# A change to a kernel

A Trainium2 kernel in raw Bass. Each change is traced through the code before it is run; then its result is given, and at the end why.

## The inputs

From the reference program:

~~~python
D_MODEL = 1024
BATCH = 1
SEQ = 256
DEPTH = 1
GRID_W = 64
CTX_LEN = 256
RMS_EPS = 1e-6
SHORT_CONV = 3
D_HYENA = 512
HYENA_ORDER = 2
HYENA_EMB_BANDS = 16
HYENA_EMB_DIM = 1 + 2 * HYENA_EMB_BANDS
HYENA_FILTER_HIDDEN = 64
HYENA_DECAY_TARGET = 1e-2
HYENA_MIN_DECAY = math.log(HYENA_DECAY_TARGET) / 1.5
HYENA_MAX_DECAY = math.log(HYENA_DECAY_TARGET) / 0.3
MLSTM_HEADS = 4
MLSTM_HEAD_DIM = 128
D_MLSTM = MLSTM_HEADS * MLSTM_HEAD_DIM
MLSTM_CHUNK = 128
N_BRANCHES = 2
HY_COLS = (HYENA_ORDER + 1) * D_HYENA
ML_COLS = 4 * D_MLSTM
GATE_COLS = 4 * MLSTM_HEADS
MERGE_COLS = N_BRANCHES * D_MODEL
ML_START = HY_COLS
GATE_START = ML_START + ML_COLS
MERGE_START = GATE_START + GATE_COLS
D_IN_PROJ = MERGE_START + MERGE_COLS
N_EXPERTS = 16
EC_CAPACITY_FACTOR = 2
D_FF_EXPERT = 2 * D_MODEL
DEPTH_2 = 2
HEAD_DIM = 64
ATTN_GROUPS = ((128, 1), (512, 4), (2048, 16))
N_GROUPS = len(ATTN_GROUPS)
HEADS_PER_GROUP = 6
N_ATTN_HEADS = N_GROUPS * HEADS_PER_GROUP
def setup_inputs(seed=0):
    out = dict(first_inputs(seed))
    for name, value in second_inputs(seed + 1).items():
        if name != "x":
            out[name + "_2"] = value
    return out
def setup_inputs(seed=0):
    import zlib
    import numpy as np
    out = dict(_drawn_inputs(seed))
    spreads = {}
    factors = {'b_ada': 3.164,
     'norm_mix_g': 8.0,
     'norm_ffn_g': 38.953,
     'hy_f_b1': 8.0,
     'hy_f_w2': 2.803,
     'hy_f_b2': 7.081,
     'hy_f_w3': 2.897,
     'ml_norm_g': 64.0,
     'rel_bias_2': 8.0,
     'b_in_2': 8.0,
     'ctx': 8.0,
     'c_ctx': 8.0,
     'b_in': 4.856,
     'ml_conv': 8.0,
     'w_branch_ml': 2.889,
     'final_norm_g': 2.704}
    for name, (base, spread) in spreads.items():
        noise = np.random.default_rng([zlib.crc32(name.encode()), seed]).standard_normal(out[name].shape)
        drawn = base * np.exp(spread * noise) if base else spread * noise
        out[name] = __import__('jax').numpy.asarray(drawn.astype(out[name].dtype))
    for name, factor in factors.items():
        out[name] = (out[name] * factor).astype(out[name].dtype)
    return out
~~~

## The kernel

This version passes the check below. Parts that the changes do not touch are left out, as marked.

~~~python
from contextlib import ExitStack
import numpy as np
import concourse.bass as bass
from concourse import mybir
F32 = mybir.dt.float32
F32R = mybir.dt.float32r
ACT = mybir.ActivationFunctionType
ALU = mybir.AluOpType
AX = mybir.AxisListType
P = 128
T = 256
D = 1024
# ... lines 13 to 25 left out
EXPERTS, CAP, FF = 16, 32, 2048
# ... lines 27 to 48 left out
    def add(self, name, n, engines="V"):
        self.first[name] = len(self.engine)
        for i in range(n):
            e = engines[i % len(engines)]
            self.per[e] += 1
            self.engine.append(e)
            self.count.append(self.per[e])
# ... lines 56 to 67 left out
def norm_units(units, name, turned, early):
# ... lines 69 to 71 left out
    units.add(f"{name}.last", 1, "V")
    units.freed_before(units.at(name, early), units.at(f"{name}.last"))
# ... lines 74 to 112 left out
def plan_units():
# ... lines 114 to 157 left out
    u.add("cols", 1)
# ... lines 159 to 169 left out
    u.add("bc5", 2, "A")
# ... lines 171 to 177 left out
        u.add(f"brl{c}", 1)
    u.add("yo1", 2)
    u.add("brl3", 1)
    for c in range(4):
        u.add(f"brh{c}", 1)
    u.add("shiftrow", 1)
    u.add("out1", 3)
    u.add("h2T.0", 2, "A")
    u.add("out1.last", 1)
# ... lines 187 to 192 stand in the diff
def kernel_program(nc, a, k, out):
    U = plan_units()
    with ExitStack() as ctx:
        def sb(name, cols, rows=P):
            return ctx.enter_context(nc.sbuf_tensor(name + "_sb", [rows, cols], F32))
        def sem(name):
            return ctx.enter_context(nc.semaphore(name))
        bank = [ctx.enter_context(nc.psum_tensor(f"bank{i}", [P, 512], F32)) for i in range(8)]
        arena_r = {}
        with ExitStack() as places:
            def part_tensor(name, cols):
                return places.enter_context(nc.sbuf_tensor(name + "_parts", [P, cols], F32R))
# ... lines 205 to 218 left out
        sm = sb("sm", 640)
# ... lines 220 to 222 left out
        def region(off, *dims):
            n = int(np.prod(dims))
            v = arena[:, off:off + n]
            if len(dims) == 2:
                return v.rearrange("p (a b) -> p a b", a=dims[0])
            if len(dims) == 3:
                return v.rearrange("p (a b c) -> p a b c", a=dims[0], b=dims[1])
            if len(dims) == 4:
                return v.rearrange("p (a b c d) -> p a b c d", a=dims[0], b=dims[1], c=dims[2])
            return v
# ... lines 233 to 235 left out
        x3 = x[:].rearrange("p (t d) -> p t d", t=2)
# ... lines 237 to 285 left out
        fnorm = region(16048, D)
        acc = region(21552, 2, D)
        sgs = region(23616, 2, P)
        sgT = region(23872, T)
        xg = region(24128, KD, CAP)
        sact = region(24616, 512)
        hact = region(25128, 512)
        hTs = region(25640, 4, P)
        ysb = region(26152, T)
        affn = region(26408, 2, 16)
        rank = region(26440, 2, 2)
# ... lines 297 to 302 stand in the diff
        qka = region(0, 18, T)
        va = region(4608, 2, AH * AD)
        relB = region(6912, AH, T)
        qkr = region(11520, 16, T)
        vr = region(15616, 2, 2048)
        sc = region(19712, 9, P)
        vbias_a = region(19712, AH * AD)
        rm = region(20864, 2, 2, T)
        pT = region(22016, 9, P)
# ... lines 312 to 382 left out
        names = """x_landed ctx_landed pack_b_landed pack_ac_landed tables_landed sin1_landed sin2_landed w3_landed
# ... lines 384 to 386 left out
            y_spec z_folded half_dft_landed merged_ready bc_diag dve_step act_step var_ready sqrt_ready unit_done freed_act
            freed_dve rel_saved rel_ready moe_landed xn2_ready x1_ready aff_ready rank_ready sel_ready
            row_masked row_spread gathered slots_used xg_copied xg_scaled sg_copied hact a_read hT_evac
            sgT_evac y_evac scat_done acc_done lay_landed vr_landed ln1_landed ln2_landed hi_ready
            lo_ready x_hi out_saved y_ready exp_done x_done yr_ready sc_ready
# ... lines 392 to 394 left out
        expert_landed = [sem(f"expert{i}_landed") for i in range(XRING)]
# ... lines 396 to 418 left out
        def in_slots(c0, *last):
            first = len(slots)
            for i, (unit, j) in enumerate(last):
# ... lines 422 to 454 left out
        PER_EXPERT = 12
        N_POST = N_PRE + PER_EXPERT * EXPERTS
# ... lines 457 to 479 left out
        for l in range(DEPTH_2):
# ... lines 481 to 501 left out
            for i in range(2):
                add_chunks(("mixo", l), a["w_out_2"][l], 512 * i, 512, U.at(f"mixo{l}", 1) if i == 0 else U.at(f"mixo{l}.last"))
# ... lines 504 to 508 left out
            for i in range(NF // 2):
                src = a["w_ffn_down_2"][l][2 * P * i:2 * P * (i + 1)].rearrange("(k p) c -> p k c", p=P)
                add_half(("down", l), src, U.at(f"down{l}.last"), i < NF // 2 - 1)
# ... lines 512 to 531 left out
        def wait_emptied(eng, name, n=None):
            last = {}
# ... lines 534 to 544 left out
        def _(sp):
# ... lines 546 to 560 left out
            for n, (parts, last) in enumerate(slots):
                if n >= RING:
# ... lines 563 to 567 left out
                    sp.wait_ge(s["unit_done"], slots[n - RING][1] + 1)
                load(n, parts)
                if n == S_ADA[0, 1]:
                    sp.dma_start(win.rearrange("p a b c -> p (a b c)"), k["win"]).then_inc(s["win_landed"], 16)
                    sp.dma_start(x3, a["x"][0].rearrange("(t p) d -> p t d", p=P)).then_inc(s["x_landed"], 16)
                if n == S_KC:
                    sp.dma_start(ctxn, a["ctx"][0].rearrange("(t p) d -> p t d", p=P)).then_inc(s["ctx_landed"], 16)
            sp.wait_ge(s["unit_done"], U.at("brh3") + 1)
# ... lines 576 to 579 left out
            sp.wait_ge(s["unit_done"], U.at("out1", 1) + 1)
            expert_load(0, 3)
            expert_load(0, 4)
            sp.wait_ge(s["unit_done"], U.at("out1.last") + 1)
            for c in range(5, XRING):
                expert_load(0, c)
            with sp.Fori(0, EXPERTS - 2, 2) as e:
                for c in range(XRING, XRING + 2 * PER_EXPERT):
                    sp.wait_ge(s["slots_used"], e * PER_EXPERT + (c - XRING + 1))
                    expert_load(e + c // PER_EXPERT, c % PER_EXPERT, c)
            for c in range(XRING, 2 * PER_EXPERT):
                sp.wait_ge(s["slots_used"], (EXPERTS - 2) * PER_EXPERT + c - XRING + 1)
                expert_load(EXPERTS - 2 + c // PER_EXPERT, c % PER_EXPERT, c)
            for n, (src, _, _, _) in enumerate(halves):
                if n < RING:
                    sp.wait_ge(s["slots_used"], EXPERTS * PER_EXPERT - XRING + EXPERT_RING[n] + 1)
                elif halves[n - RING][3]:
                    sp.wait_ge(s["slots_used"], EXPERTS * PER_EXPERT + halves[n - RING][3])
                else:
                    sp.wait_ge(s["unit_done"], halves[n - RING][2] + 1)
                sp.dma_start(half(n)[0], src).then_inc(half_landed[n % RING], 16)
                for l in range(DEPTH_2):
                    i = n - half_at["va", l] - RING
                    if n == (RING - 1 if l == 0 else half_at["ff", 0] + RING + 3):
                        if l == 0:
                            sp.wait_ge(s["slots_used"], EXPERTS * PER_EXPERT)
# ... lines 606 to 624 left out
            for i in range(4):
                t, h = divmod(i, 2)
                sp.wait_ge(s["y_ready"], i + 1)
                sp.dma_start(out[0, t * P:(t + 1) * P, 512 * h:512 * h + 512],
                             x3[:, t, 512 * h:512 * h + 512]).then_inc(s["out_saved"], 16)
# ... lines 630 to 632 left out
        def _(pool):
# ... lines 634 to 643 left out
            pool.wait_ge(s["unit_done"], U.at("filt6", 1) + 1)
# ... lines 645 to 648 left out
            def low_parts(m0, m1):
                for m in range(m0, m1):
# ... lines 651 to 653 left out
                    for q in range(4):
                        c = slice(512 * q, 512 * q + 512)
# ... lines 656 to 659 left out
            pool.wait_ge(s["unit_done"], U.at("num3.1") + 1)
            for dst, src in ((ltmask.rearrange("p t s -> p (t s)"), k["ltmask"]), (iota, k["iota"]),
                             (w_router, a["w_router"][0].rearrange("(p k) c -> p k c", p=P)),
                             (fnorm, spread_row(a["final_norm_g"], 0, D))):
# ... lines 664 to 670 left out
        def _(act):
            A = nc.scalar
            chain = [0]
            def link(ins):
                chain[0] += 1
                ins.then_inc(s["act_step"], 1)
                act.wait_ge(s["act_step"], chain[0])
            def take(name, i=0):
                u = U.at(name, i)
                assert U.engine[u] == "A", name
                act.wait_ge(s["unit_done"], u + 1)
                return bank[u % 8]
# ... lines 683 to 701 left out
            def ada_row(batch, i):
                b = take(f"ada{batch}.{i}")
                if batch:
                    act.wait_ge(s["unit_done"], U.at(f"adacol{batch - 1}", 3) + 1)
# ... lines 706 to 758 left out
            act.dma_start(rel_table, relbuf.unsqueeze(1).broadcast_to([AH, P, 384])).then_inc(s["rel_saved"], 16)
# ... lines 760 to 767 left out
            act.wait_ge(s["unit_done"], U.at("filtK", 7) + 1)
# ... lines 769 to 827 left out
            for h in range(HEADS):
# ... lines 829 to 832 left out
                for t in range(2):
                    b = take(f"inter{h}.{t}")
                    if h:
                        act.wait_ge(s["freed_dve"], U.count[U.at(f"num{h - 1}.{t}")])
# ... lines 837 to 841 left out
            def turned_rows(o):
                b = take(f"uT{o}", 0)
                if o:
                    act.wait_ge(s["unit_done"], U.at("uf0", 3) + 1)
# ... lines 846 to 849 left out
            for name, dst in (("bc2", bc2), ("bc5", bc5)):
# ... lines 851 to 861 left out
                high_part(S_OUT + i)
            act.wait_ge(s["unit_done"], U.at("brl3") + 1)
            for i in range(2):
                high_part(N_PRE + i)
            for t in range(2):
                for i in range(2):
                    give(A.copy(hT3[:, 4 * i:4 * i + 4, t * P:(t + 1) * P],
                                take(f"h2T.{t}", i)[:].rearrange("p (k t) -> p k t", k=4)))
            root(3, sm[:, 8:10], sm[:, 4:6])
# ... lines 871 to 884 stand in the diff
                    act.wait_ge(half_landed[n % RING], 16 * (n // RING + 1))
                    A.copy(half(n, ring_r)[1], half(n)[0]).then_inc(s["hi_ready"], 1)
                high_made[0] = max(high_made[0], count)
            root(4, sm[:, 8:10], sm[:, 4:6])
            nroot = [4]
            folds = [0]
            def take2(name, i=0):
                high_parts(halves_by(name, i) + AHEAD)
                return take(name, i)
            def set_aside(name, i, c=None):
                high_parts(halves_by(name, 2 * i + 1) + AHEAD)
                for j in range(2):
                    u, n = U.at(name, 2 * i + j), folds[0]
                    folds[0] += 1
                    act.wait_ge(s["unit_done"], u + 1)
                    if n >= 3:
                        act.wait_ge(s["folded"], n - 2)
                    A.activation(spare[:, n % 3], bank[u % 8][:, T:2 * T], ACT.Identity,
                                 bias=0.0 if c is None else colC[:, c + j:c + j + 1]).then_inc(s["spared"], 1)
            def take_folded(name, i=0, c=None):
# ... lines 905 to 908 left out
                return bank[u % 8]
# ... lines 910 to 912 left out
            def high_x(name, t):
                for i in range(2):
                    u = U.at(f"{name}.{t}", i)
                    act.wait_ge(s["unit_done"], u + 1)
                    A.copy(hTp[i][:, :, 0, t * P:(t + 1) * P],
                           bank[u % 8][:].rearrange("p (k t) -> p k t", k=4)).then_inc(s["x_hi"], 1)
# ... lines 919 to 929 left out
            for l in range(DEPTH_2):
# ... lines 931 to 955 left out
                for i in range(8):
                    b = take_folded(f"gr{l}.{i}", 0, l * P + E_GG + 2 * i)
                    if i >= 2:
                        act.wait_ge(s["freed_dve"], U.count[U.at(f"yrT{l}.{i - 2}")])
# ... lines 960 to 963 left out
                high_parts(halves_by(f"mixo{l}.last") + AHEAD)
# ... lines 965 to 968 left out
                for i in range(2, NF // 2):
                    b = take_folded(f"ffg{l}.{i}")
                    if i < 4:
                        act.wait_ge(s["freed_dve"], U.count[U.at(f"ffun{l}", i - 2)])
                    else:
                        act.wait_ge(s["freed_dve"], U.count[U.at(f"ffu{l}.{i - 2}")])
                    give(A.activation(gtmp[:, i % 2], b[:], ACT.Silu))
                    set_aside(f"ffu{l}.{i}", 0)
                high_parts(halves_by(f"down{l}.last") + AHEAD)
                norm_parts(f"xT{l + 1}" if l < DEPTH_2 - 1 else None)
        @block.vector
        def _(dve):
            V = nc.vector
            chain = [0]
            def link(ins):
                chain[0] += 1
                ins.then_inc(s["dve_step"], 1)
                dve.wait_ge(s["dve_step"], chain[0])
            def take(name, i=0):
                u = U.at(name, i)
                assert U.engine[u] == "V", name
                dve.wait_ge(s["unit_done"], u + 1)
                return bank[u % 8]
            def give(ins):
                ins.then_inc(s["freed_dve"], 1)
            def tt(o, i0, i1, op=ALU.mult):
                return V.tensor_tensor(o, i0, i1, op)
            def stt(o, i0, sc, i1, op0, op1):
                return V.scalar_tensor_tensor(o, i0, sc, i1, op0, op1)
# ... lines 998 to 1001 left out
            dve.wait_ge(s["freed_dve"], U.count[U.at("pack_b")])
            dve.sem_inc(s["cols_ready"], 1)
            def sine_arg(b, col, dst, tmp):
# ... lines 1005 to 1007 left out
                link(V.tensor_scalar(tmp, dst, 1 / (2 * np.pi), magic, ALU.mult, ALU.add))
                link(V.tensor_scalar(tmp, tmp, -magic, None, ALU.add))
                link(stt(dst, tmp, -c1, dst, ALU.mult, ALU.add))
                link(stt(dst, tmp, -c2, dst, ALU.mult, ALU.add))
# ... lines 1012 to 1015 left out
            dve.sem_inc(s["sin_arg1"], 1)
            dve.sem_inc(s["freed_dve"], 1)
# ... lines 1018 to 1024 left out
            dve.sem_inc(s["sin_arg2"], 1)
            dve.sem_inc(s["freed_dve"], 1)
            bn = sm[:, 64:64 + 48].rearrange("p (t h c) -> p t h c", t=4, h=2)
            def mean_square(src3, t0, n):
                for t in range(n):
                    for h in range(2):
                        ins = V.bn_stats(bn[:, t0 + t, h], src3[:, t, h * 512:(h + 1) * 512])
                    link(ins)
                    link(V.bn_aggr(sm[:, 16 + 2 * (t0 + t):18 + 2 * (t0 + t)], bn[:, t0 + t].rearrange("p h c -> p (h c)")))
# ... lines 1034 to 1038 left out
            def ada_row(batch, i):
                b = take(f"ada{batch}.{i}")
                if batch:
                    dve.wait_ge(s["unit_done"], U.at(f"adacol{batch - 1}", 3) + 1)
# ... lines 1043 to 1053 left out
            mean_square(x3, 0, 2)
            variance(0)
            dve.sem_inc(s["var_ready"], 1)
            filter_products("filt3", 3, 3)
            inv_root(1, sm[:, 4:6], sm[:, 8:10], sm[:, 12:14])
            for t in range(2):
                ins = V.tensor_scalar(xn[:, t], x3[:, t], sm[:, 12 + t:13 + t], None, ALU.mult)
# ... lines 1061 to 1065 left out
            dve.wait_ge(s["freed_dve"], U.count[U.at("reltab")])
            dve.sem_inc(s["rel_ready"], 1)
            ada_row(0, 3)
            def ada_columns(batch):
# ... lines 1070 to 1073 left out
                dve.wait_ge(s["freed_dve"], U.count[U.at(f"adacol{batch}", 3)])
                link(tt(adaT[:, c0:c0 + 16], adaT[:, c0:c0 + 16], colA[:, c0:c0 + 16].unsqueeze(2).broadcast_to([P, 16, 2]), ALU.add))
            def make_diag(chunk, dst, signal):
                for d in range(8):
                    ins = V.tensor_scalar(dst[:, d], ident[:], adaT[:, 8 * chunk + d, 0:1], None, ALU.mult)
                ins.then_inc(signal, 1)
            def gains(g0, j, r0, gc):
                link(stt(gcol[:, g0:g0 + 8], adaT[:, r0:r0 + 8, j], 1.0, colA[:, gc:gc + 8], ALU.add, ALU.mult))
# ... lines 1082 to 1084 left out
            dve.sem_inc(s["m_ready"], 1)
            def modulate(name, dst3, g0, src, sh0=0):
                for i in range(4):
                    if U.engine[U.at(name, i)] == "V":
                        b = take(name, i)
                        for j in range(2):
                            d = 2 * i + j
                            ins = V.tensor_scalar(dst3[:, d], b[:, j * T:(j + 1) * T], gcol[:, g0 + d:g0 + d + 1],
                                                  adaT[:, sh0 + d, src:src + 1], ALU.mult, ALU.add)
# ... lines 1094 to 1098 left out
            dve.sem_inc(s["ctx_var"], 1)
            dve.wait_ge(s["ctx_sqrt"], 1)
            link(V.reciprocal(sm[:, 14:16], sm[:, 10:12]))
            for t in range(2):
                ins = V.tensor_scalar(ctxn[:, t], ctxn[:, t], sm[:, 14 + t:15 + t], None, ALU.mult)
# ... lines 1104 to 1117 left out
            dve.sem_inc(s["filt_sum"], 1)
# ... lines 1119 to 1140 left out
            for i in range(1, 8, 2):
                b = take("filtK", i)
                o, f, q = i // 4, (i // 2) % 2, i % 2
                give(V.tensor_scalar(filtK[:, o, q, f], b[:], dftw[:, f:f + 1], None, ALU.mult))
# ... lines 1145 to 1147 left out
            dve.wait_ge(s["unit_done"], U.at("kc", 1) + 1)
# ... lines 1149 to 1159 left out
            link(tt(gl[:, 0:64].rearrange("p (s c) -> p s c", s=4), b[:, 0:64].rearrange("p (s c) -> p s c", s=4),
                    b_rows[:, 512:528].unsqueeze(1).broadcast_to([P, 4, 16]), ALU.add))
            for d in range(2):
                link(V.tensor_scalar(nlf[:, :, d], G4[:, :, 2 * d + 1], -1.0, 0.0, ALU.mult, ALU.max))
                link(stt(wk[:, :, d], G4[:, :, 2 * d + 1], -1.0, G4[:, :, 2 * d + 1], ALU.mult, ALU.max))
            dve.sem_inc(s["softplus_arg"], 1)
            dve.sem_inc(s["freed_dve"], 1)
            dve.wait_ge(s["softplus_l"], 1)
            link(tt(gl[:, 64:96], gl[:, 64:96], gl[:, 96:128], ALU.add))
            dve.sem_inc(s["lf_ready"], 1)
# ... lines 1170 to 1175 left out
            dve.wait_ge(s["freed_dve"], U.count[U.at("crow", 1)])
            link(V.tensor_reduce(rsm[:, 0:2], rw(1).rearrange("p (d t) -> p d t", d=2), AX.X, ALU.max))
            link(V.tensor_scalar(rsm[:, 0:2], rsm[:, 0:2], 0.0, None, ALU.max))
            link(V.tensor_scalar(rsm[:, 2:4], rsm[:, 0:2], -1.0, None, ALU.mult))
            link(tt(rsm[:, 4:5], rsm[:, 0:1], rw(0)[:, T - 1:T], ALU.subtract))
            link(tt(rsm[:, 5:6], rsm[:, 1:2], rw(0)[:, T:T + 1], ALU.subtract))
            dve.sem_inc(s["w_row_arg"], 1)
            give(V.tensor_copy(rw(2), take("xrow", 0)[0:4, :]))
            give(V.tensor_copy(rw(3), take("xrow", 1)[0:4, :]))
            dve.wait_ge(s["freed_dve"], U.count[U.at("xrow", 1)])
# ... lines 1186 to 1189 left out
            dve.sem_inc(s["inter_arg"], 1)
            link(V.tensor_scalar(tri, tri, -BIG, BIG, ALU.mult, ALU.add))
# ... lines 1192 to 1195 left out
            dve.sem_inc(s["freed_dve"], 1)
# ... lines 1197 to 1199 left out
            for i in range(2):
                b = take("kcn", i)
                for d in range(2):
                    w0 = 48 + (d * 2 + i) * 4
                    ins = tt(kw[:, d, i].rearrange("p (h c) -> p h c", h=4), b[:].rearrange("p (h c) -> p h c", h=4),
                             mcols[:, w0:w0 + 4].unsqueeze(2).broadcast_to([P, 4, P]))
# ... lines 1206 to 1208 left out
            dve.wait_ge(s["unit_done"], U.at("state", 3) + 1)
# ... lines 1210 to 1214 left out
            b = take("cols")
            link(V.tensor_copy(mcols[:, 0:48], b[:, 0:48]))
            link(V.tensor_scalar(mcols[:, 16:32], mcols[:, 16:32], float(DH) ** -0.5, None, ALU.mult))
            dve.sem_inc(s["cols_ready"], 1)
            dve.sem_inc(s["freed_dve"], 1)
            def w_distance(h):
                b = take(f"mb{h}")
                if h >= 2:
                    dve.wait_ge(s["unit_done"], U.at(f"num{h - 2}.1") + 1)
                elif h == 0:
                    dve.wait_ge(s["unit_done"], U.at("hc", 3) + 1)
                for d in range(2):
                    for i in range(2):
                        c = (d * 2 + i) * 4 + h
                        ins = stt(W[:, h % 2, 2 * d + i], b[:, d * T:(d + 1) * T], mcols[:, c:c + 1], tri[:, d, i],
# ... lines 1230 to 1233 left out
                dve.sem_inc(s["w_arg"], 1)
                dve.sem_inc(s["freed_dve"], 1)
            for h in range(HEADS):
# ... lines 1237 to 1239 left out
                for d in range(2):
                    wd = W[:, h % 2, 2 * d:2 * d + 2].rearrange("p i t -> p (i t)")
                    ins = stt(wd, b[:], float(DH) ** -0.5, wd, ALU.mult, ALU.mult)
# ... lines 1243 to 1253 left out
            def spectrum(o):
                b = take(f"uT{o}", 1)
                if o:
                    dve.wait_ge(s["unit_done"], U.at("uf0", 3) + 1)
                give(V.tensor_copy(unat[:, 1], b[:]))
                if o:
# ... lines 1260 to 1262 left out
                    dve.wait_ge(s["unit_done"], U.at("yo0", 1) + 1)
                for f in range(2):
# ... lines 1265 to 1272 left out
                    dve.wait_ge(s["freed_dve"], U.count[U.at(f"uf{o}", 2 * f + 1)])
                dve.sem_inc(s["y_spec"], 1)
            spectrum(0)
            dve.wait_ge(s["freed_dve"], U.count[U.at("num3.1")])
            den = NUM[:, :, :, :, 128:129].rearrange("p t h d c -> p (t h d) c")[:, :, 0]
            dn = sm[:, 24:40]
            link(stt(dn, den, -1.0, den, ALU.mult, ALU.max))
# ... lines 1280 to 1285 left out
            link(tt(nv[:, :, 0:128], nv[:, :, 0:128], dn.unsqueeze(2).broadcast_to([P, 16, P])))
# ... lines 1287 to 1290 left out
            link(V.tensor_scalar(sm[:, 32:40], sm[:, 32:40], 1.0 / DH, EPS, ALU.mult, ALU.add))
            dve.sem_inc(s["var_ready"], 1)
            inv_root(2, sm[:, 32:40], sm[:, 40:48], sm[:, 48:56])
            link(tt(hm, hm, sm[:, 48:56].unsqueeze(2).broadcast_to([P, 8, P])))
            dve.sem_inc(s["hm_ready"], 1)
            terms = Utmp[:, 2].rearrange("p (c s t) -> p c s t", c=2, s=2)
            for i in range(2):
                b = take("yo0", i)[:].rearrange("p (c s t) -> p c s t", c=2, s=2)
                c = slice(2 * i, 2 * i + 2)
# ... lines 1300 to 1305 left out
                dve.wait_ge(s["freed_dve"], U.count[U.at("yo0", i)])
            for i in range(2):
                b = take("hT", i)
                for j in range(2):
                    h = 2 * i + j
                    ins = stt(YB[:, h], b[:, j * T:(j + 1) * T], colB[:, D_MLG + h:D_MLG + h + 1], oT[:, h], ALU.mult, ALU.mult)
# ... lines 1312 to 1319 left out
            for i in range(2):
                b = take("yo1", i)[:].rearrange("p (c s t) -> p c s t", c=2, s=2)
                c = slice(2 * i, 2 * i + 2)
# ... lines 1323 to 1330 left out
                dve.wait_ge(s["freed_dve"], U.count[U.at("yo1", i)])
# ... lines 1332 to 1334 left out
            for c in range(4):
# ... lines 1336 to 1341 left out
                dve.wait_ge(s["freed_dve"], U.count[U.at(f"brh{c}")])
# ... lines 1343 to 1345 left out
            link(tt(wg_router, w_router, gcol[:, 16:24].unsqueeze(2).broadcast_to([P, KD, 16])))
            dve.sem_inc(s["router_scaled"], 1)
            give(V.tensor_copy(shift_row, take("shiftrow")[:, 0:16]))
            wait_emptied(dve, "bc2")
            for i in range(4):
                n, t = divmod(i, 2)
                u = U.at("out1", i) if i < 3 else U.at("out1.last")
                b = take("out1", i) if i < 3 else take("out1.last")
                dve.wait_ge(s["freed_dve"], U.count[u] - 1)
                link(tt(mtmp[:, 2], b[:], bc2[:, 512 * n:512 * n + 512]))
                v = x3[:, t, 512 * n:512 * n + 512]
                give(tt(v, v, mtmp[:, 2], ALU.add))
# ... lines 1358 to 1373 stand in the diff
            link(ins)
            dve.sem_inc(s["freed_dve"], 1)
            link(V.tensor_reduce(sm[:, 24:26], affn, AX.X, ALU.max))
            link(tt(affn, affn, sm[:, 24:26].unsqueeze(2).broadcast_to([P, 2, 16]), ALU.subtract))
            dve.sem_inc(s["soft_arg"], 1)
            dve.wait_ge(s["aff_exp"], 1)
            link(V.tensor_reduce(sm[:, 26:28], affn, AX.X, ALU.add))
            link(V.reciprocal(sm[:, 28:30], sm[:, 26:28]))
            link(tt(affn, affn, sm[:, 28:30].unsqueeze(2).broadcast_to([P, 2, 16])))
            dve.sem_inc(s["aff_ready"], 1)
            give(V.tensor_copy(affT, take("affT")[0:16, 0:T]))
            dve.wait_ge(s["freed_dve"], U.count[U.at("affT")])
            def select(e):
                tt(aff1, affT, ident[0:16, bass.ds(e, 1)].broadcast_to([16, T])).then_inc(s["row_masked"], 1)
                dve.wait_ge(s["row_spread"], e + 1)
                row = bank[3][:, T:2 * T]
                for t in range(2):
                    own = affn[:, t, bass.ds(e, 1)]
                    V.tensor_scalar(rjunk[0][:, t], row, own, 0.0, ALU.is_gt, ALU.add, accum_out=rank[:, 0, t:t + 1])
                    ins = V.scalar_tensor_tensor(rjunk[1][:, t], row, own, ltmask[:, t], ALU.is_equal, ALU.mult,
# ... lines 1394 to 1398 left out
                for t in range(2):
                    ins = V.tensor_scalar(sel[:, t], iota, rank[:, 0, t:t + 1], sm[:, 12 + t:13 + t], ALU.is_equal, ALU.mult)
                ins.then_inc(s["sel_ready"], 1)
            def gathered_tokens(e):
                dve.wait_ge(s["gathered"], e + 1)
                got = bank[1][:, 0:T].rearrange("p (d c) -> p d c", d=KD)
                tt(xg, got, gcol[:, 16:24].unsqueeze(2).broadcast_to([P, KD, CAP])).then_inc(s["xg_scaled"], 1)
                dve.wait_ge(s["xg_scaled"], e + 1)
                tt(xg, xg, adaT[:, 24:32, 0:1].broadcast_to([P, KD, CAP]), ALU.add).then_inc(s["xg_copied"], 1)
            def gated_selection(e):
                dve.wait_ge(s["sel_ready"], e + 1)
                for t in range(2):
                    ins = V.tensor_scalar(sgs[:, t].rearrange("p (g c) -> p g c", g=4),
                                          iota.unsqueeze(1).broadcast_to([P, 4, CAP]),
                                          rank[:, 0, t:t + 1], affn[:, t, bass.ds(e, 1)], ALU.is_equal, ALU.mult)
# ... lines 1414 to 1417 left out
            V.memset(acc, 0.0).then_inc(s["acc_done"], 1)
            def expert(e, last=False):
                if not last:
                    select(e + 1)
                dve.wait_ge(s["slots_used"], e * PER_EXPERT + 8)
                dve.wait_ge(s["a_read"], e + 1)
                tt(hact, bank[1][:], sact).then_inc(s["hact"], 1)
                dve.wait_ge(s["sg_turned"], e + 1)
                V.tensor_copy(sgT, bank[3][:, 0:T]).then_inc(s["sgT_evac"], 1)
                if not last:
                    gated_selection(e + 1)
                dve.wait_ge(s["hT_turned"], e + 1)
                V.tensor_copy(hTs.rearrange("p c t -> p (c t)"), bank[2][:]).then_inc(s["hT_evac"], 1)
                if not last:
                    gathered_tokens(e + 1)
                if last:
                    dve.wait_ge(s["acc_done"], EXPERTS)
                    wait_emptied(dve, "bc5")
# ... lines 1436 to 1441 stand in the diff
                    return
                for n in range(4):
                    o = acc[:, :, n * T:(n + 1) * T]
                    ins = tt(o, bank[4 + n][:].rearrange("p (t d) -> p t d", t=2), o, ALU.add)
                ins.then_inc(s["acc_done"], 1)
# ... lines 1447 to 1471 stand in the diff
                def summed(i):
                    c, t = order[i]
                    b = held[c, t] = take(name, i) if i < 3 else take(f"{name}.last")
                    link(stt(b[:], x3[:, t, 512 * c:512 * c + 512], ALPHA, b[:], ALU.mult, ALU.add))
                    return V.bn_stats(bn[:, t, c], b[:])
                def normed(t, ins):
                    nonlocal signalled
                    link(ins)
                    link(V.bn_aggr(sm[:, 24 + 2 * t:26 + 2 * t], bn[:, t].rearrange("p h c -> p (h c)")))
                    dve.sem_inc(s["var_ready"], 1)
# ... lines 1482 to 1484 left out
                    for c in range(2):
                        b = held[c, t][:]
                        ins = stt(b, b, sm[:, 24 + 2 * t:25 + 2 * t], w[:, 0, 512 * c:512 * c + 512], ALU.subtract, ALU.mult)
                    link(ins)
                    inv_root(nroot[0], sm[:, 25 + 2 * t:26 + 2 * t], sm[:, 8 + t:9 + t], sm[:, 16 + t:17 + t])
                    for c in range(2):
                        ins = stt(x3[:, t, 512 * c:512 * c + 512], held[c, t][:], sm[:, 16 + t:17 + t],
                                  w[:, 1, 512 * c:512 * c + 512], ALU.mult, ALU.add)
# ... lines 1493 to 1495 left out
                        dve.sem_inc(s["freed_dve"], 1)
# ... lines 1497 to 1519 left out
            def fold(name, i, outs=None):
                b = bank[U.at(name, 2 * i) % 8]
                for j in range(2):
                    n, v = folds[0], bank[U.at(name, 2 * i + j) % 8]
# ... lines 1524 to 1529 left out
            def fold_first(name, i):
                b = fold(name, i)
                dve.sem_inc(s["freed_dve"], 1)
                return b
            for l in range(DEPTH_2):
# ... lines 1535 to 1543 left out
                for i in range(9):
                    fold(f"qka{l}", i, qka[:, 2 * i:2 * i + 2])
                    dve.sem_inc(s["freed_dve"], 2)
                def attention_out(j):
                    b = take(f"attn{l}.{j}")
                    for t in range(2):
                        ins = V.tensor_scalar(ya[:, t, j * AD:(j + 1) * AD], b[:, t * AD:(t + 1) * AD], sm[:, 62 + t:63 + t], None, ALU.mult)
                    give(ins)
                relg = relB.rearrange("p (g j) t -> p g j t", g=NG)
                for j in range(HPG):
                    b0, b1, b2 = (take(f"score{l}.{j}", i) for i in range(3))
                    if j:
                        dve.wait_ge(s["unit_done"], U.at(f"pT{l}.{j - 1}", 2) + 1)
                    else:
                        dve.wait_ge(s["freed_dve"], U.count[U.at(f"va{l}", 5)])
# ... lines 1559 to 1561 left out
                    give(stt(sc[:, 0:3], b0[:, 0:384].rearrange("p (g t) -> p g t", g=3), scale, relg[:, :, j, P:T], ALU.mult, ALU.add))
                    give(stt(c1[:, 0:2], b1[:].rearrange("p (g t) -> p g t", g=2), scale, relg[:, 0:2, j], ALU.mult, ALU.add))
                    give(stt(c1[:, 2], b2[:, 0:T], scale, relg[:, 2, j], ALU.mult, ALU.add))
                    dve.wait_ge(s["freed_dve"], U.count[U.at(f"score{l}.{j}", 2)])
                    V.tensor_reduce(sm[:, 56:57], sc[:, 0:3], AX.XY, ALU.max)
                    link(V.tensor_reduce(sm[:, 57:58], sc[:, 3:9], AX.XY, ALU.max))
                    link(V.tensor_scalar(sm[:, 58:60], sm[:, 56:58], -1.0, None, ALU.mult))
                    dve.sem_inc(s["sc_ready"], 1)
# ... lines 1570 to 1573 left out
                    if QKR_AT[j]:
                        for i in range(QKR_AT[j]):
                            hh = sum(QKR_AT[:j]) + i
                            b2 = fold_first(f"qkr{l}.{j}", i)[:].rearrange("p (q t) -> p q t", q=2)
                            cos2 = rope[:, 0].unsqueeze(1).broadcast_to([P, 2, T])
                            sin2 = rope[:, 1].unsqueeze(1).broadcast_to([P, 2, T])
# ... lines 1580 to 1589 left out
                    if j:
                        dve.wait_ge(s["freed_dve"], U.count[U.at(f"attn{l}.{j - 1}")])
# ... lines 1592 to 1598 left out
                for h in range(RH):
                    b = take(f"rs{l}.{h}")
                    if h >= 2:
                        dve.wait_ge(s["unit_done"], U.at(f"ro{l}.{h - 2}", 1) + 1)
                    give(tt(pr[:, h % 2], b[:, 0:384], decay[:, h]))
                for h in range(RH):
                    for t in range(2):
                        dve.wait_ge(s["freed_act"], U.count[U.at(f"ro{l}.{h}", t)])
                        c = 2 * (2 * h + t)
                        link(V.bn_stats(bn[:, 0, 0], yr[:, t, h * 512:(h + 1) * 512]))
                        link(V.bn_aggr(sm[:, 24 + c:26 + c], bn[:, 0, 0]))
                mvr = sm[:, 24:40].rearrange("p (n c) -> p n c", c=2)
                link(V.tensor_scalar(sm[:, 0:8], mvr[:, :, 1], LN_EPS, None, ALU.add))
                dve.sem_inc(s["var_ready"], 1)
                nroot[0] += 1
                root8 = nroot[0]
                for n in range(8):
                    fold(f"gate{l}", n)
                    dve.sem_inc(s["freed_dve"], 1)
# ... lines 1618 to 1621 left out
                    link(V.tensor_scalar(v, v, sm[:, 24 + 2 * n:25 + 2 * n], sm[:, 16 + n:17 + n], ALU.subtract, ALU.mult))
                    if t == 1:
                        dve.sem_inc(s["yr_ready"], 1)
                for c in range(8):
                    fold(f"gr{l}.{c}", 0)
                    dve.sem_inc(s["freed_dve"], 1)
# ... lines 1628 to 1646 left out
                if l == 0:
                    dve.wait_ge(s["x_done"], 4)
                layer_norm(f"mixo{l}", ((0, 0), (0, 1), (1, 0), (1, 1)), ln1, s["ln1_landed"], 32 * (l + 1),
                           s["x_done"], 8 * l + 4, f"x2T{l}", 8 * l + 4)
# ... lines 1651 to 1654 left out
                for i in range(2, NF // 2):
                    fold(f"ffg{l}.{i}", 0)
                    dve.sem_inc(s["freed_dve"], 1)
# ... lines 1658 to 1665 left out
                layer_norm(f"down{l}", ((0, 0), (1, 0), (0, 1), (1, 1)), ln2, s["ln2_landed"], 32 * (l + 1),
                           s["x_done"] if inner else s["y_ready"], 8 * (l + 1) if inner else 0,
                           f"xT{l + 1}" if inner else None, 8 * (l + 1))
        @block.tensor
        def _(pe):
            M = nc.tensor
            def open_unit(name, i=0):
# ... lines 1673 to 1676 left out
                return bank[u % 8]
            def close(ins):
                ins.then_inc(s["unit_done"], 1)
            def mm(o, l, r, first=True, last=True):
                return M.matmul(o, l, r, start=first, stop=last)
            def tr(o, i):
                return M.transpose(o, i, ident[:])
            def gemm_T(name, i, w, cols, xT, nk=KD):
                b = open_unit(name, i)
                for j, c in enumerate(cols):
# ... lines 1687 to 1887 left out
            b = open_unit("cols")
# ... lines 1889 to 1948 left out
            for i, (name, dg) in enumerate((("bc2", diag), ("bc5", diag5))):
# ... lines 1950 to 1970 left out
            def turn_out(t):
                wait_emptied(pe, "out1" if t == 0 else "out1.last", 3 if t == 0 else 1)
                for i in range(2):
                    b = open_unit(f"h2T.{t}", i)
                    for j in range(4):
                        ins = tr(b[:, j * P:(j + 1) * P], x3[:, t, 4 * i + j:D:8])
# ... lines 1977 to 1985 left out
            for q in range(KD):
                ins = mm(b[:, 0:16], adaT[:, 24 + q, 0:1].broadcast_to([P, P]), w_router[:, q], q == 0, q == KD - 1)
            close(ins)
            for n in range(2):
                for t in range(2):
                    if n + t == 2:
                        split_N("out1.last", 0, S_OUT + 2, merged_pair, 1, between=lambda: turn_out(0))
# ... lines 1993 to 2005 left out
            def spread_gates(e):
                pe.wait_ge(s["row_masked"], e + 1)
                mm(bank[3][:, T:2 * T], ones[0:16], aff1).then_inc(s["row_spread"], 1)
            def gather(e):
                pe.wait_ge(s["sel_ready"], e + 1)
                for d in range(KD):
                    for t in range(2):
                        ins = mm(bank[1][:, d * CAP:(d + 1) * CAP], x3[:, t, d:D:8], sel[:, t], t == 0, t == 1)
# ... lines 2014 to 2016 left out
            def expert(e, pair, second, last=False):
                def slot_of(c, n):
                    place = PER_EXPERT * second + c
                    pe.wait_ge(expert_landed[place % XRING], 16 * (place // XRING + 1) + pair * (16 * PER_EXPERT // XRING))
                    return expert_slot(place, n)
                pe.wait_ge(s["xg_copied"], e + 1)
                for c in range(8):
                    w = slot_of(c, 2)
                    o = bank[c // 4]
                    for q in range(2):
                        kt_ = 2 * (c % 4) + q
                        for g in range(4):
                            ins = mm(o[32 * g:32 * g + 32, :], xg[:, kt_], w[:, q, 512 * g:512 * g + 512], kt_ == 0, kt_ == 7)
                    ins.then_inc(s["slots_used"], 1)
                    if c == 3 and not last:
                        spread_gates(e + 1)
                pe.wait_ge(s["sg_copied"], e + 1)
                if not last:
                    pe.wait_ge(s["sel_ready"], e + 2)
                for t in range(2):
                    ins = tr(bank[3][:, t * P:(t + 1) * P], sgs[:, t])
                ins.then_inc(s["sg_turned"], 1)
                pe.wait_ge(s["hact"], e + 1)
                for c in range(4):
                    ins = tr(bank[2][:, c * P:(c + 1) * P], hact[:, c:512:4])
                ins.then_inc(s["hT_turned"], 1)
                if not last:
                    gather(e + 1)
                pe.wait_ge(s["hT_evac"], e + 1)
                for r in range(4):
                    w = slot_of(8 + r, 4)
                    for c in range(4):
                        for g in range(4):
                            ins = mm(bank[0][32 * g:32 * g + 32, 0:T], hTs[:, c, 32 * r:32 * r + 32], w[:, c, T * g:T * (g + 1)],
                                     r + c == 0, r + c == 6)
                    ins.then_inc(s["slots_used"], 1)
                pe.wait_ge(s["y_evac"], e + 1)
                pe.wait_ge(s["sgT_evac"], e + 1)
                pe.wait_ge(s["acc_done"], e + 1)
                for t in range(2):
                    for g in range(4):
                        ins = mm(bank[4 + g][:, t * T:(t + 1) * T], sgT[32 * g:32 * g + 32, t * P:(t + 1) * P], ysb[32 * g:32 * g + 32])
                ins.then_inc(s["scat_done"], 1)
            with pe.Fori(0, EXPERTS - 2, 2) as e:
                expert(e, e, 0)
# ... lines 2062 to 2068 stand in the diff
                return high, low
            def mm3(o, lhs, rhs, first, last):
                mm(o, lhs[0], rhs[0], first, False)
                mm(o, lhs[0], rhs[1], False, False)
                return mm(o, lhs[1], rhs[0], False, last)
            def both(pair, *at):
                return tuple(v[at] for v in pair)
            def tokens(q, t):
                v = hTp[q // 4][:, q % 4, :, t * P:(t + 1) * P]
                return v[:, 0], v[:, 1]
# ... lines 2079 to 2091 left out
            def cols_T(o, n, c, xT, nk):
                w = weights(n)
                for q in range(nk):
                    ins = mm3(o, both(w, slice(None), q, slice(c, c + P)), both(xT, slice(None), q), q == 0, q == nk - 1)
# ... lines 2096 to 2101 left out
            def turn_x(name, t, count):
                for i in range(2):
                    pe.wait_ge(s["x_done"], count + 2 * t + i + 1)
                    b = open_unit(f"{name}.{t}", i)
                    for j in range(4):
                        d = 4 * i + j
                        ins = tr(b[:, j * P:(j + 1) * P], x3[:, t, d * P:(d + 1) * P])
                    close(ins)
            def first_chunk_N(name, n, turned, count):
                for t in range(2):
                    b = open_unit(name, t)
                    for q in range(KD):
# ... lines 2114 to 2118 left out
                        ins = mm3(b[:], tokens(q, t), both(w, slice(None), q % 4), q == 0, q == KD - 1)
                        if t == 1 and q == 3:
                            ins.then_inc(s["slots_used"], 1)
                    close(ins)
            def chunk_N(name, i0, n, width, xT, made=None):
# ... lines 2124 to 2126 left out
                for h in range(steps):
# ... lines 2128 to 2130 left out
                    for t in range(2):
                        for q in range(nk):
                            kt_ = h * nk + q
                            x_ = tokens(kt_, t) if xT is hTp else both(xT, slice(None), kt_, slice(t * P, (t + 1) * P))
                            ins = mm3(banks[t][:, 0:width], x_,
                                      both(w, slice(None), q, slice(0, width)), kt_ == 0, kt_ == KD - 1)
                        if h == steps - 1:
                            close(ins)
                    if h < steps - 1:
                        ins.then_inc(s["slots_used"], 1)
# ... lines 2141 to 2146 stand in the diff
                for i in range(9):
                    unit_wide(f"qka{l}", i, half_at["qka", l] + i)
                wait_emptied(pe, f"qka{l}")
                def attention(j):
                    wait_emptied(pe, f"pT{l}.{j}")
                    if j == 0:
                        wait_emptied(pe, f"va{l}")
                    b = open_unit(f"attn{l}.{j}")
                    for t in range(2):
# ... lines 2156 to 2235 left out
                for t in range(2):
                    b = open_unit(f"mixo{l}", 2) if t == 0 else open_unit(f"mixo{l}.last")
                    for q in range(KD):
# ... lines 2239 to 2242 left out
                        ins = mm3(b[:], both(mergedp, slice(None), q, slice(t * P, (t + 1) * P)), both(w, slice(None), q % 4),
                                  q == 0, q == KD - 1)
                        if t == 1 and q == 3:
                            ins.then_inc(s["slots_used"], 1)
# ... lines 2247 to 2260 left out
                banks = [open_unit(f"down{l}", i) for i in range(3)] + [open_unit(f"down{l}.last")]
                def down_product(i, t, c):
                    w = weights(half_at["down", l] + i)
                    for q in range(2):
                        kt_ = 2 * i + q
                        ins = mm3(banks[2 * t + c][:], both(hFp, slice(None), kt_, slice(t * P, (t + 1) * P)),
                                  both(w, slice(None), q, slice(512 * c, 512 * c + 512)), kt_ == 0, kt_ == NF - 1)
                    if i == NF // 2 - 1:
                        close(ins)
                    elif (t, c) == (1, 1):
                        ins.then_inc(s["slots_used"], 1)
# ... lines 2272 to 2300 left out
    tt = np.linspace(0.0, 1.0, T, dtype=f)[:, None]
# ... lines 2302 to 2380 left out
~~~

## The check

Each version is built for the chip and then run in the instruction-level simulator with its race detector on. The run must end, and the outputs must be finite and agree with the reference within bounds. A version can fail by a data race, a semaphore race, a deadlock, NaN or inf, wrong values, a read of memory that it has not written, or a refusal by the build. The simulator fills memory that was never written with NaN and refuses most reads of bytes that still belong to an earlier tile.

## Change 1, to the kernel above

~~~diff
--- before.py
+++ after.py
@@ -187,6 +187,7 @@
     u.add("h2T.1", 2, "A")
     u.add("route", 1)
     u.add("affT", 1)
+    u.add("result", 2)
     for l in range(DEPTH_2):
         layer_units(u, l)
     return u
@@ -297,6 +298,7 @@
         affT = arena[0:16, 26504:26760]
         diag5 = region(17424, 8, P)
         bc5 = region(28712, D)
+        gate_rows = region(5376, T)
         wg_router = region(17072, KD, 16)
         shift_row = region(17200, 16)
         rjunk = region(4096, 2, T), region(4608, 2, T)
@@ -871,14 +873,16 @@
             A.activation(cst[:, 3:4], cst[:, 1:2], ACT.Exp)
             act.wait_ge(s["soft_arg"], 1)
             A.activation(affn.rearrange("p t e -> p (t e)"), affn.rearrange("p t e -> p (t e)"), ACT.Exp).then_inc(s["aff_exp"], 1)
-            def expert(e):
+            def expert(e, last=False):
                 act.wait_ge(s["slots_used"], e * PER_EXPERT + 4)
                 A.activation(sact, bank[0][:], ACT.Silu).then_inc(s["a_read"], 1)
+                if last:
+                    return
                 act.wait_ge(s["slots_used"], e * PER_EXPERT + 12)
                 A.copy(ysb, bank[0][:, 0:T]).then_inc(s["y_evac"], 1)
             with act.Fori(0, EXPERTS - 1) as e:
                 expert(e)
-            expert(EXPERTS - 1)
+            expert(EXPERTS - 1, True)
             high_made = [0]
             def high_parts(count):
                 for n in range(high_made[0], min(count, len(halves))):
@@ -1358,16 +1362,16 @@
                 dve.wait_ge(s["freed_dve"], U.count[u])
                 ins = V.bn_stats(bn[:, t, n], v)
             link(ins)
-            def rms(kroot):
+            def rms(kroot, stats):
                 for t in range(2):
-                    link(V.bn_aggr(sm[:, 16 + 2 * t:18 + 2 * t], bn[:, t].rearrange("p h c -> p (h c)")))
+                    link(V.bn_aggr(sm[:, 16 + 2 * t:18 + 2 * t], stats[:, t].rearrange("p h c -> p (h c)")))
                 m2 = sm[:, 16:20].rearrange("p (t c) -> p t c", c=2)
                 link(tt(sm[:, 4:6], m2[:, :, 0], m2[:, :, 0]))
                 link(tt(sm[:, 4:6], sm[:, 4:6], m2[:, :, 1], ALU.add))
                 link(V.tensor_scalar(sm[:, 4:6], sm[:, 4:6], EPS, None, ALU.add))
                 dve.sem_inc(s["var_ready"], 1)
                 inv_root(kroot, sm[:, 4:6], sm[:, 8:10], sm[:, 12:14])
-            rms(3)
+            rms(3, bn)
             b = take("route")
             for t in range(2):
                 ins = stt(affn[:, t], b[:, t * 16:(t + 1) * 16], sm[:, 12 + t:13 + t], shift_row, ALU.mult, ALU.add)
@@ -1436,6 +1440,12 @@
                     for t in range(2):
                         link(tt(acc[:, t], acc[:, t], bc5))
                         link(tt(x3[:, t], x3[:, t], acc[:, t], ALU.add))
+                    for g in range(4):
+                        rows_ = slice(32 * g, 32 * g + 32)
+                        ins = V.tensor_copy(gate_rows[rows_], bc5[rows_, g * T:(g + 1) * T])
+                    link(ins)
+                    dve.wait_ge(s["slots_used"], EXPERTS * PER_EXPERT)
+                    tt(ysb, bank[0][:, 0:T], gate_rows).then_inc(s["y_evac"], 1)
                 dve.wait_ge(s["scat_done"], e + 1)
                 dve.wait_ge(s["acc_done"], e + 1)
                 if last:
@@ -1447,25 +1457,25 @@
             with dve.Fori(0, EXPERTS - 1) as e:
                 expert(e)
             expert(EXPERTS - 1, True)
+            result = [bank[4 + n][:].rearrange("p (t d) -> p t d", t=2) for n in range(4)]
+            quarter = [slice(n * T, (n + 1) * T) for n in range(4)]
+            quarter_bn = sm[:, 64:64 + 48].rearrange("p (t h c) -> p t h c", t=2, h=4)
             for n in range(4):
-                cols = slice(n * T, (n + 1) * T)
-                ins = tt(acc[:, :, cols], bank[4 + n][:].rearrange("p (t d) -> p t d", t=2),
-                         bc5[:, cols].unsqueeze(1).broadcast_to([P, 2, T]))
-            ins.then_inc(s["acc_done"], 1)
-            dve.wait_ge(s["acc_done"], EXPERTS + 1)
-            for h in range(2):
-                cols = slice(h * 512, h * 512 + 512)
-                for t in range(2):
-                    ins = tt(x3[:, t, cols], x3[:, t, cols], acc[:, t, cols], ALU.add)
-                link(ins)
-                for t in range(2):
-                    ins = V.bn_stats(bn[:, t, h], x3[:, t, cols])
+                ins = tt(result[n], result[n], x3[:, :, quarter[n]], ALU.add)
             link(ins)
-            rms(4)
             for t in range(2):
-                for h in range(2):
-                    v = x3[:, t, 512 * h:512 * h + 512]
-                    stt(v, v, sm[:, 12 + t:13 + t], fnorm[:, 512 * h:512 * h + 512], ALU.mult, ALU.mult).then_inc(s["x_done"], 1)
+                for n in range(4):
+                    ins = V.bn_stats(quarter_bn[:, t, n], result[n][:, t])
+            link(ins)
+            rms(4, quarter_bn)
+            for t in range(2):
+                for n in range(4):
+                    ins = stt(x3[:, t, quarter[n]], result[n][:, t], sm[:, 12 + t:13 + t], fnorm[:, quarter[n]], ALU.mult, ALU.mult)
+                    if n % 2:
+                        ins.then_inc(s["x_done"], 1)
+            dve.wait_ge(s["x_done"], 4)
+            dve.sem_inc(s["acc_done"], 1)
+            dve.sem_inc(s["freed_dve"], 2)
             nroot, folds = [4], [0]
             def layer_norm(name, order, w, landed_sem, landed_count, signal, signalled, turned=None, n0=0):
                 held = {}
@@ -2062,7 +2072,6 @@
                 expert(e + 1, e, 1)
             expert(EXPERTS - 2, EXPERTS - 2, 0)
             expert(EXPERTS - 1, EXPERTS - 2, 1, True)
-            pe.wait_ge(s["acc_done"], EXPERTS + 1)
             def weights(n):
                 pe.wait_ge(s["lo_ready"], n + 1)
                 low, high = half(n, ring_r)
@@ -2141,6 +2150,7 @@
             for l in range(DEPTH_2):
                 if l == 0:
                     turn_x(f"xT{l}", 0, 0)
+                    pe.wait_ge(s["acc_done"], EXPERTS + 1)
                 first_chunk_N(f"va{l}", half_at["va", l], f"xT{l}", 8 * l)
                 for i in range(1, 3):
                     chunk_N(f"va{l}", 2 * i, half_at["va", l] + 2 * i, 512 if i < 2 else 128, hTp)
~~~

### Trace

**Step 1. The hunks in order.**
- `plan_units`: `u.add("result", 2)` adds two units, engine "V" by default, after `affT` and before the layer units.
- `gate_rows = region(5376, T)`: a new arena view, columns 5376 to 5631.
- ScalarE `expert`: the last trip stops after `sact` and no longer writes `ysb` or increments `y_evac`.
- `rms` takes a statistics view.
- VectorE last expert: fills `gate_rows` from `bc5`, waits on `slots_used`, then writes `ysb` from bank 0 and increments `y_evac`.
- VectorE after the experts: sums into banks 4 to 7, takes quarter statistics and writes `x3`, with four `x_done` increments. Then `acc_done` rises by 1 and `freed_dve` by 2.
- TensorE: the wait `acc_done >= EXPERTS + 1` moves from before the layers to after `turn_x("xT0", 0, 0)`.

**Step 2. The last `ysb`.** `y_evac` gets 15 increments from ScalarE (experts 0 to 14) and the 16th from VectorE: `tt(ysb, bank[0][:, 0:T], gate_rows).then_inc(s["y_evac"], 1)`. TensorE waits `y_evac >= e + 1`, which is 16 at e = 15. Could VectorE's increment stand in for one of ScalarE's? VectorE first waits `slots_used >= 192`, and TensorE reaches 192 only after passing `y_evac >= 15` in expert 14. So it cannot. The same wait puts the write after the scatter of expert 14 in TensorE's order, and before that VectorE waits `acc_done >= 16`, which its own add issues after `scat_done` 15. The old `ysb` has therefore been read.

**Step 3. Bank 0.** At 192 the last of the r = 3 matmuls has completed, and it carries the increment. ScalarE's read of bank 0 for `sact` was earlier, and VectorE passed `a_read >= 16`. No second engine is on bank 0. One PSUM input and one SBUF input is a legal VectorE pair.

**Step 4. Values of the gate.** Group g of `ysb` holds model columns gT to (g+1)T for 32 slots. `gate_rows[rows_]` takes `bc5[rows_, g * T:(g + 1) * T]`, and `bc5` is a row spread over the partitions. Both starts are at partition 32g, so they share a quadrant. The four copies write disjoint rows and the last is linked; VectorE is a strict FIFO, and the semaphore on the fourth copy stands behind the first three. Does 5376 to 5631 overlap `rjunk`? That ends at 4608 + 512 = 5120. Other users of those columns at this time stand in left-out lines, so nothing is claimed of them.

**Step 5. Arithmetic.** For the last expert, acc (experts 0 to 14) is multiplied by `bc5` and added to `x3`; banks 4 to 7 then hold the already gated share of expert 15. `tt(result[n], result[n], x3[:, :, quarter[n]], ALU.add)` gives the full sum, with shapes [P, 2, 256] on both sides. It comes after `scat_done >= 16`, so TensorE has stopped writing these banks. Does any gather still read `x3`? `gathered_tokens(15)` waited for `gathered >= 16` in expert 14. Closed there.

**Step 6. Statistics.** `quarter_bn` has 2 x 4 x 6 = 48 columns, sm 64 to 111, the same columns as `bn`. `bn_aggr` reads 24 values per token tile, four equal groups of 256. The add is linked before the statistics, and these are linked before `rms`. The outputs to `x3` signal on n = 1 and n = 3, that is after columns 0 to 511 and 512 to 1023. `turn_x` asks for `x_done` 1 and 2 for t = 0, whose transposes read exactly those halves. The counts agree.

**Step 7. The new units.** A unit index is used in three ways. `take` waits `unit_done >= u + 1`; `bank[u % 8]` gives the place; and `count` gives the `freed_dve` value. For `freed_dve` the diff supplies the two increments: `dve.sem_inc(s["freed_dve"], 2)`. Who raises `unit_done` by two for `result`? The only printed increment is TensorE's `close`: `ins.then_inc(s["unit_done"], 1)`. The diff adds no `open_unit("result")`, no `close` and no `sem_inc` on `unit_done`; its TensorE hunks only remove and add one wait. The last expert's scatter increments `scat_done` alone.

**Step 8. Running the counts.** Let N be the number of units through `affT`. In the passing code each index has one close, so `unit_done` is N there. Now `result` is N and N + 1, and `xT0.0` is N + 2 and N + 3. TensorE runs `turn_x("xT0", 0, 0)` and closes twice: `unit_done` = N + 2. ScalarE's `high_x` for unit 0 waits `unit_done >= u + 1` = N + 3. TensorE goes on to `first_chunk_N`, whose products read `tokens(q, t)`, the parts that `high_x` writes. Any wait there for those parts lies in left-out lines 2114 to 2118, as does any turn of tile 1 between the products. If those products wait first, both engines stop here.

**Step 9. Could later closes hide the shortage?** Suppose tile 1 is turned before the first product, and ScalarE goes on. Every later wait is still two closes ahead of the unit it means. A middle case is the attention: `take("score0.0", i)` would need two closes beyond that score unit, while later TensorE work depends on the scores. At the end, `take("down1.last")` waits for the index of the last unit plus 1, the full total M. TensorE can supply only M - 2. No later close exists, so `y_ready` never reaches 4 and the output DMAs never finish. On printed increments the hang holds on any schedule. Lines 1673 to 1676 of `open_unit` are not printed; nothing printed indicates that they make up skipped units.

**Step 10. The moved wait.** The two `xT0.0` transposes now start before `acc_done >= 17`. The `result` indices shift their banks by two, and N mod 8 cannot be formed from the printed plan. They do wait on `x_done`, whose first increment follows the linked sums and statistics of all four banks. The outputs for later quarters still read banks 5 to 7 then, so a bank overlap would be possible only for an unlucky N; it is left open.

**Step 11. Weighing.** The last-expert gating, the residual sum and the `x_done` counts close. The planned `result` units have their release counted but no completion, which leaves `unit_done` two short for every layer unit. That is certain on all schedules, first met at `xT0.0` or soon after, and ranks above the unsettled bank question. The forecast is a hang.

Verdict before the run: it deadlocks (chance of passing: 7 in 100).

### Result

The version deadlocked.

~~~text
DeadlockException: Deadlock detected!
simulate(): machine quiescent with 29 timeline(s) still parked — deadlock:
  core 0 I-1658: parked on SemWait { wait: SyncWait { sync_type: semaphore, id: 157, ant_name: Some("unit_done"), wait_mode: sem_ge_imm, wait_value: Some(161), wait_reg: None }, receive_overhead_ns: 8 }
  core 0 I-3970: parked on SemWait { wait: SyncWait { sync_type: semaphore, id: 157, ant_name: Some("unit_done"), wait_mode: sem_ge_imm, wait_value: Some(161), wait_reg: None }, receive_overhead_ns: 11 }
  core 0 I-398: parked on SemWait { wait: SyncWait { sync_type: semaphore, id: 171, ant_name: Some("slots_used"), wait_mode: sem_ge_imm, wait_value: Some(193), wait_reg: None }, receive_overhead_ns: 0 }
[cut]
~~~

## Trying a fix

Steps 7 and 8 found this fault. The two waits on `unit_done` for 161, which name no engine, fit N + 3 with N = 158. `slots_used` 193 is the first layer slot. The message is cut. TensorE must supply the two missing counts before `xT0.0`.

~~~diff
--- before.py
+++ after.py
@@ -2073,4 +2073,5 @@
             expert(EXPERTS - 2, EXPERTS - 2, 0)
             expert(EXPERTS - 1, EXPERTS - 2, 1, True)
+            pe.sem_inc(s["unit_done"], 2)
             def weights(n):
                 pe.wait_ge(s["lo_ready"], n + 1)
~~~

TensorE raises `unit_done` from 158 to 160, so the first `xT0.0` close gives 161. No wait uses the two counts as proof of data, and VectorE has already passed the wait for `affT`. With N = 158, `xT0.0` takes banks 0 and 1, whose readers have finished; banks 4 to 7 stay behind `acc_done`. The remaining risk is that left-out lines use the columns of `gate_rows`; a pass is likely. Chance of passing: 86 in 100.

The patched version passed the check.

The pass confirms that the two counts were missing and that nothing behind them fails the check; the patched version was not run on a chip. The patch cures the fault and adds no wait, so the early `xT0.0` turn stays. The "must" of the try is too strong: no printed line ties the two counts to a point before `xT0.0`. Counts raised after its closes and before TensorE's first wait on a layer result would also meet the wait for 161. `sem_inc` proves no completion of the scatter, which `scat_done` still guards. N = 158 and the bank numbers stay likely readings, and the columns of `gate_rows` were not tested alone.

## Why change 1 failed

The rule comes from the code: `unit_done` is one running count, and `take` and `high_x` wait for `u + 1`, so every planned index needs one completion increment as well as its release. Before the change `affT` was followed directly by the layer units, and each index had its one close. A chip would hang too, since nothing else raises the semaphore (not run).

The trace in hindsight. The forecast was right. Step 7 decided it by asking who raises `unit_done` for `result`, and step 8 put the first stop at the right count.

Step 10 is false twice. "The two `xT0.0` transposes" are two units of four, so eight transposes. "Still read banks 5 to 7" should be banks 4 to 7: after the first `x_done`, the t = 1 trip has yet to read `result[0]`, bank 4.

Its open bank question gets a likely answer: with N = 158, `xT0.0` has indices 160 and 161, banks 0 and 1. The patched version keeps that order and passed.

Steps 8 and 9 leaned on unprinted lines of `first_chunk_N` and `open_unit`; the message supports the early stop.

To carry over. When a change adds entries to a plan that numbers units for a running semaphore, count for each new index both the completion increment and the release increment, since a release alone leaves every later wait short.
